# A change to a kernel

A Trainium2 kernel in Tile for eight cores. Each change is traced through the code before it is run; then its result is given, and at the end why.

## The inputs

From the reference program:

~~~python
D_MODEL = 2048
BATCH = 1
SEQ = 256
DEPTH = 2
HEAD_DIM = 128
N_HEADS_TOTAL = D_MODEL // HEAD_DIM
N_HEADS_C = N_HEADS_TOTAL // 4
N_HEADS_A = (N_HEADS_TOTAL - N_HEADS_C) // 2
N_HEADS_B = N_HEADS_TOTAL - N_HEADS_C - N_HEADS_A
DIFF_QK_DIM = HEAD_DIM // 2
WIDTH_A = N_HEADS_A * HEAD_DIM
WIDTH_B = N_HEADS_B * HEAD_DIM
WIDTH_C = N_HEADS_C * HEAD_DIM
MIX_WIDTH = WIDTH_A + WIDTH_B + WIDTH_C
IN_COLS = 3 * WIDTH_A + 3 * WIDTH_B + 2 * WIDTH_C
DILATION_PATTERNS = ((128, 1), (512, 4), (2048, 16))
BLK = 128
CHUNK = 128
ROPE_THETA = 500000.0
ROPE_FRACTION = 4
FFN_DIM = 5632
CONV_WIDTH = 3
EPS = 1e-6
kernel_name = "hybrid_dilated_diff_sgu_convffn"
_first_inputs = setup_float32
_narrow_inputs = setup_float32
~~~

The reference program's inputs, by name, type and shape, before any split over the cores:

~~~text
x: bfloat16 [1, 256, 2048]
norm_mix: bfloat16 [2, 2048]
w_in: bfloat16 [2, 2048, 5632]
lambda_q1: bfloat16 [2, 64]
lambda_k1: bfloat16 [2, 64]
lambda_q2: bfloat16 [2, 64]
lambda_k2: bfloat16 [2, 64]
diff_subln: bfloat16 [2, 128]
sgu_ln_g: bfloat16 [2, 512]
sgu_ln_b: bfloat16 [2, 512]
sgu_w: bfloat16 [2, 4, 128, 128]
sgu_b: bfloat16 [2, 4, 128]
w_out: bfloat16 [2, 2048, 2048]
norm_ffn: bfloat16 [2, 2048]
w_up: bfloat16 [2, 2048, 11264]
conv_w: bfloat16 [2, 3, 11264]
conv_b: bfloat16 [2, 11264]
w_down: bfloat16 [2, 5632, 2048]
norm_final: bfloat16 [2048]
~~~

## The kernel

This version passes the check below. Parts that the changes do not touch are left out, as marked.

~~~python
import math
import numpy as np
import concourse.bass as bass
from concourse import mybir
ALU = mybir.AluOpType
AF = mybir.ActivationFunctionType
AX = mybir.AxisListType
BF = mybir.dt.bfloat16
F32 = mybir.dt.float32
P = 128
NC = 8
D = 2048
S = 256
KT = D // P
# ... lines 15 to 27 left out
def _tables():
    def rope(head_dim):
        rd = head_dim // 4
        inv = 1.0 / (500000.0 ** (np.arange(0, rd, 2, dtype=np.float64) / rd))
        ang = np.arange(S, dtype=np.float64)[:, None] * inv[None, :]
        return np.cos(ang).T, np.sin(ang).T
# ... lines 34 to 56 left out
    mask = -np.concatenate([full[:, :P, :P], full[:, P:, :]], axis=2)
# ... lines 58 to 73 left out
    mf = np.concatenate([mask[kinds], flags], axis=2)
    return trig.astype(np.float32), mf.astype(np.float32)
def kernel(tc, ins, outs):
    import ml_dtypes
    nc = tc.nc
    V, A, G, T, SY = nc.vector, nc.scalar, nc.gpsimd, nc.tensor, nc.sync
# ... lines 80 to 87 left out
    with (
        tc.tile_pool(name="wts", bufs=1) as wts,
        tc.tile_pool(name="cst", bufs=1) as cst,
        tc.tile_pool(name="net", bufs=1) as net,
        tc.tile_pool(name="act", bufs=2) as act,
        tc.tile_pool(name="pacc", bufs=3, space=bass.MemoryType.PSUM) as pacc,
        tc.tile_pool(name="psc", bufs=1, space=bass.MemoryType.PSUM) as psc,
        tc.tile_pool(name="pmi", bufs=3, space=bass.MemoryType.PSUM) as pmi,
    ):
        xtt = wts.tile([P, 2, D], BF, tag="wup", name="xtt")
        xt = [xtt[:, h] for h in range(2)]
        identt = cst.tile([P, P], BF, name="ident")
        A.dma_start(out=identt[:], in_=d_eye[:, :])
        ident = identt[:]
        g0r = cst.tile([16, P], BF, name="g0r")
        A.dma_start(out=g0r[:], in_=ins["norm_mix"][0].rearrange("(k p) -> k p", p=P))
# ... lines 104 to 106 left out
        for i, n in enumerate(("lambda_q1", "lambda_k1", "lambda_q2", "lambda_k2")):
            A.dma_start(out=lamr[:, i], in_=ins[n][:, :])
        A.dma_start(out=rows1[0:2, :], in_=ins["diff_subln"][:, :])
        ctab = cst.tile([P, 2 * S + 2 * P], BF, name="ctab")
        trig, tri = ctab, ctab[:, 2 * S + P : 2 * S + 2 * P]
        mflag = cst.tile([P, 3 * P + 8], F32, name="mflag")
        mask, flag = mflag[:, 0 : 3 * P], mflag[:, 3 * P :]
# ... lines 114 to 126 left out
        w_out, w_up, w_dn = [None] * 2, [None] * 2, [None] * 2
        qoff = ps_ * 256 + (ps_ // 3) * 1536
        koff = qoff + 768 - (ps_ // 6) * 768
        voff = qoff + 1536 - (ps_ // 6) * 1024
        why = "the core index is in range(8)"
        qoff, koff, voff = (
# ... lines 133 to 138 stand in the diff
                    d.ins, o.ins.name,
                    mybir.DependencyInfo(mybir.DependencyClass.Sync, mybir.DependencyReason.DATA),
                    reason="bound the bulk loads in flight",
# ... lines 142 to 148 stand in the diff
                after(d, gate)
            bulk.append(d)
        def load_in(l, gate=None):
            for j, off in ((2, voff), (0, qoff), (1, koff)):
                t = wts.tile([P, KT, 256], BF, name=f"win{j}")
                src = ins["w_in"][l].rearrange("(k p) c -> p k c", p=P)
# ... lines 155 to 218 left out
                G.dma_start(out=rows[CV + 86 : CV + 88, 64 * g : 64 * g + 64], in_=ins["conv_b"][:, bass.ds(o + 640, 64)])
            G.dma_start(out=rows[92:94, :], in_=ins["norm_mix"][1][bass.ds(pg_ * 256, 256)].rearrange("(m p) -> m p", p=P))
            G.dma_start(out=rows[94:96, :], in_=ins["norm_final"][:].rearrange("(m p) -> m p", p=P))
        def ccol(l, j, t):
            if t == 5:
                return CV + (80 + l * 3 + j if j < 3 else 86 + l)
# ... lines 225 to 230 stand in the diff
            load_up(0, g)
        ones = cst.tile([P, P], F32, name="ones")
        V.memset(ones[:], 1.0)
        onesb = cst.tile([P, P], BF, name="onesb")
        V.memset(onesb[:], 1.0)
# ... lines 236 to 243 left out
        mixall = [[net.tile([P, NC, 2, P], BF, name=f"mx{h}") for h in range(2)]] * 2
# ... lines 245 to 252 left out
        ):
            nsem = [0]
            def gather(dst, src):
                s = cc.sems[nsem[0]]
                nsem[0] += 1
                pat = "R p f -> S p R f" if len(src.shape) == 2 else "R p a f -> S p R a f"
                inc = cc.remote_dma_broadcast_einops(dst, src, remote_sem=s, repeat=pat)
                cc.wait_inc(s, inc, acquire=[dst])
            def rscatter(dst, src):
                s = cc.sems[nsem[0]]
                nsem[0] += 1
                inc = cc.remote_dma_broadcast_einops(dst, src, remote_sem=s, rearrange="R p S f -> S p R f")
# ... lines 265 to 269 left out
            def start_x(h):
                A.activation(rsi[0][h][:].rearrange("p c f -> p (c f)"), xt[h], AF.Square, scale=D**-0.5, accum_out=ssq0[h][:])
                for c in range(4):
                    tp = pmi.tile([P, 4, P], BF, name="mi")
                    for i in range(4):
                        k = c * 4 + i
                        T.transpose(tp[:, i], xt[h][:, k * P : (k + 1) * P], ident)
                    V.tensor_tensor(out=gx0[h][:, c * 4 : c * 4 + 4], in0=tp[:], in1=g0[:, c * 4 : c * 4 + 4].unsqueeze(2).broadcast_to([P, 4, P]), op=ALU.mult)
            def own_x():
                for h in range(2):
                    tp = pmi.tile([P, 2, P], BF, name="mi")
                    for i in range(2):
                        T.transpose(tp[:, i], xo[:, h, i * P : (i + 1) * P], ident)
                    V.tensor_copy(out=xs[h][:], in_=tp[:])
# ... lines 284 to 289 left out
            def setup_cols():
                cp = pmi.tile([P, P], BF, name="mi")
                T.transpose(cp[:], rows[:], ident)
# ... lines 293 to 295 left out
            ls = cst.tile([2, 2], F32, name="ls")
            le = cst.tile([2, 2], F32, name="le")
            def setup_lam1():
                lp = cst.tile([2, 2, 64], F32, name="lp")
                V.tensor_tensor(out=lp[:], in0=lamr[:, 0::2], in1=lamr[:, 1::2], op=ALU.mult)
                V.tensor_reduce(out=ls[:], in_=lp[:], axis=AX.X, op=ALU.add)
            def setup_geff():
                for l in range(2):
                    V.tensor_scalar(out=geff[:, l : l + 1], in0=cols1[:, l : 1 + l], scalar1=1.0 - lam_init[l], scalar2=flag[:, 2:3], op0=ALU.mult, op1=ALU.mult)
                V.tensor_scalar(out=geff[:], in0=geff[:], scalar1=flag[:, 3:4], scalar2=flag[:, 5:6], op0=ALU.add, op1=ALU.mult)
            def setup_lam2():
                ld = cst.tile([2, 2], F32, name="ld")
                V.tensor_tensor(out=ld[:, 0:1], in0=le[:, 1:2], in1=le[:, 0:1], op=ALU.subtract)
                dd = cst.tile([2, 2], F32, name="dd")
                V.tensor_scalar(out=dd[:], in0=ident[0:2, 0:2], scalar1=ld[:, 0:1], scalar2=None, op0=ALU.mult)
                lq = pmi.tile([P, 2], F32, name="mi")
                T.matmul(lq[:], ones[0:2, :], dd[:], start=True, stop=True)
                for l in range(2):
                    V.tensor_scalar(out=nlam[:, l : l + 1], in0=lq[:, l : l + 1], scalar1=-lam_init[l], scalar2=flag[:, 2:3], op0=ALU.add, op1=ALU.mult)
            def setup_rows1():
                cp = pmi.tile([P, 32], BF, name="mi")
                T.transpose(cp[:], rows1[:], ident[0:32, 0:32])
                V.tensor_copy(out=cols1[:], in_=cp[:])
            def setup_sgu1(l):
                wp_ = pmi.tile([P, 2, P], BF, name="mi")
                for s in range(2):
                    T.transpose(wp_[:, s], sgw[:, l, s], ident)
                V.tensor_tensor(out=wmT[l][:], in0=wp_[:], in1=tri.unsqueeze(1).broadcast_to([P, 2, P]), op=ALU.mult)
            def setup_sgu2(l):
                ra = pmi.tile([P, 2, 2, P], F32, name="mi")
# ... lines 326 to 332 stand in the diff
            def spin(n, which=1):
                t = psc.tile([P, 2, S], F32, name=f"sc{which}")
                for _ in range(n):
                    T.matmul(t[:, 0, 0:P], onesb[:], ident, start=True, stop=True)
            def warm(fn):
                A.activation(junk[:], ones[:, 0:1], fn)
            def rsqrt(out, x, eps):
                if eps is not None:
                    G.tensor_scalar(out=out, in0=x, scalar1=eps, scalar2=None, op0=ALU.add)
                    x = out
# ... lines 343 to 354 left out
            def diag(r):
                dg = act.tile([P, P], F32, name="dg")
                V.tensor_scalar(out=dg[:], in0=ident, scalar1=r[:], scalar2=None, op0=ALU.mult)
                return dg
            def bcast(dg):
                pr = pmi.tile([P, P], F32, name="mi")
                T.matmul(pr[:], ones[:], dg[:], start=True, stop=True)
                R = act.tile([P, P], F32, name="R", bufs=4)
                V.tensor_copy(out=R[:], in_=pr[:])
                return R
            def rstd_from(sqt):
                tot = act.tile([P, 1], F32, name="tot")
                V.tensor_reduce(out=tot[:], in_=sqt.rearrange("p r o -> p o r"), axis=AX.X, op=ALU.add)
                return rstd_of(tot[:], None)
            kT = [cst.tile([P, 2, S], BF, name="kT")] * 2
            vS = [cst.tile([P, 2, 256], BF, name="vS")] * 2
            ub = [cst.tile([P, 11, S + 2], BF, name=f"ub{l}") for l in range(1)] * 2
# ... lines 372 to 375 left out
            def sumsq(x2):
                pq = pmi.tile([P, 1], F32, name="mi")
                for m in range(2):
                    T.matmul(pq[:], x2[:, m], onesb[:, 0:1], start=(m == 0), stop=(m == 1))
# ... lines 380 to 385 left out
            def send_x(h, gcol, dst, dsq):
# ... lines 387 to 389 left out
                A.activation(x2[:], xs[h][:], AF.Square)
                return x2, dsq
            def send_sq(x2, dsq):
                pq = sumsq(x2)
                sqs = act.tile([P, 1], F32, name="sqs")
                V.tensor_scalar(out=sqs[:], in0=pq[:], scalar1=1.0 / D, scalar2=EPS / NC, op0=ALU.mult, op1=ALU.add)
                gather(dsq[:], sqs[:])
            def xk(l, j, h, k):
                return gx[l][j][h][:, k // 2, k % 2]
            class Mixer:
# ... lines 400 to 403 left out
                def pre(m):
                    l, h = m.l, m.h
                    m.r = rstd_of(ssq0[h][:]) if l == 0 else rstd_from(sq[l][0][h][:])
                def pre1(m):
                    m.dgr = diag(m.r)
                def pre2(m):
                    h = m.h
                    m.R = bcast(m.dgr)
                    m.cr = act.tile([P, 2, P], BF, name="cr")
                    V.tensor_tensor(out=m.cr[:, 0], in0=trig[:, h * P : (h + 1) * P], in1=m.R[:], op=ALU.mult)
                    V.tensor_tensor(out=m.cr[:, 1], in0=trig[:, S + h * P : S + (h + 1) * P], in1=m.R[:], op=ALU.mult)
                def pv_(m, k0=0, k1=KT):
                    if k0 == 0:
                        m.vac = pacc.tile([P, 256], F32, name="acc")
                    for k in range(k0, k1):
                        T.matmul(m.vac[:], xk(m.l, 0, m.h, k), w_in[m.l][2][:, k, :], start=(k == 0), stop=(k == KT - 1))
                def ev(m):
                    m.gv = act.tile([P, 256], F32, name="gv")
                    st = act.tile([P, 2], F32, name="stl")
                    m.gate_v = A.activation(m.gv[:], m.vac[:], AF.Gelu, scale=m.r[:], accum_out=st[:, 0:1])
                    gj = act.tile([P, 256], BF, name="gj")
                    A.activation(gj[:], m.gv[:], AF.Square, scale=512.0**-0.5, accum_out=st[:, 1:2])
                    gather(stat[m.l][m.h][:], st[:])
                def vs(m, eng=None):
                    if eng is None:
                        A.activation(vS[m.l][:, m.h], m.vac[:], AF.Copy, scale=m.r[:])
                    else:
                        V.tensor_scalar(out=vS[m.l][:, m.h], in0=m.vac[:], scalar1=m.r[:], scalar2=None, op0=ALU.mult)
                def pq_(m, c0=0, c1=4, k0=0, k1=KT):
                    for c in range(c0, c1):
                        if c % 2 == 0 and k0 == 0:
                            m.qk[c // 2] = pacc.tile([P, 2, P], F32, name="acc")
                        for k in range(k0, k1):
                            T.matmul(m.qk[c // 2][:, c % 2], w_in[m.l][c // 2][:, k, (c % 2) * P : (c % 2 + 1) * P], xk(m.l, 0, m.h, k), start=(k == 0), stop=(k == KT - 1))
# ... lines 438 to 440 left out
                def gelu_u(m):
                    m.gu = act.tile([P, 2, P], BF, name="gu")
                    A.activation(m.gu[:], m.uR[:], AF.Gelu, scale=flag[:, 4:5])
                def raw(m, part):
                    m.rw = m.__dict__.get("rw", {})
                    m.rw[part] = act.tile([P, 2, P], BF, name="raw", bufs=3)
                    m.gate = A.activation(m.rw[part][:], m.qk[part][:], AF.Copy)
                def rope(m, part):
                    m.rope_a(part)
                    m.rope_b(part)
                def rope_a(m, part):
                    l, raw = m.l, m.rw[part]
                    rot = pmi.tile([P, 2, P], F32, name="mi")
                    T.matmul(rot[:], trig[:, 2 * S : 2 * S + P], raw[:], start=True, stop=True)
                    t1 = act.tile([P, 2, P], BF, name="t1")
                    V.tensor_tensor(out=t1[:], in0=raw[:], in1=m.cr[:, 0:1].broadcast_to([P, 2, P]), op=ALU.mult)
                    t2 = act.tile([P, 2, P], BF, name="t2")
                    V.tensor_tensor(out=t2[:], in0=rot[:], in1=m.cr[:, 1:2].broadcast_to([P, 2, P]), op=ALU.mult)
                    m.t12 = t1, t2
                def rope_b(m, part):
                    l = m.l
                    t1, t2 = m.t12
                    if part == 1:
                        V.tensor_tensor(out=kT[l][:, :, m.hs], in0=t1[:], in1=t2[:], op=ALU.add)
                        return
                    qr = act.tile([P, 2, P], BF, name="qr")
                    V.tensor_tensor(out=qr[:], in0=t1[:], in1=t2[:], op=ALU.add)
                    m.qm = act.tile([P, 2, 2, P], BF, name="qm")
# ... lines 469 to 495 stand in the diff
                    tp = pmi.tile([P, 2, 2, P], F32, name="mi")
                    pT = act.tile([P, 2, 2, P], BF, name="pT")
                    m.pT = pT
                    for s in range(2):
                        V.reciprocal(out=rl[:, 2 * s : 2 * s + 2], in_=m.sl[:, 2 * s : 2 * s + 2])
                        A.activation(m.dg[:, 2 * s], ident, AF.Copy, scale=rl[:, 2 * s : 2 * s + 1])
                        V.tensor_scalar(out=m.dg[:, 2 * s + 1], in0=ident, scalar1=rl[:, 2 * s + 1 : 2 * s + 2], scalar2=nlam[:, l : l + 1], op0=ALU.mult, op1=ALU.mult)
                        for kb in range(h + 1):
                            for j in range(2):
                                T.matmul(tp[:, s, kb], m.E[:, s, j, kb * P : (kb + 1) * P], m.dg[:, 2 * s + j], start=(j == 0), stop=(j == 1))
                    m.tp = tp
                def tr2(m):
# ... lines 508 to 511 left out
                    else:
                        A.activation(pT[:, 1, 0 : h + 1], tp[:, 1, 0 : h + 1], AF.Copy)
                def pv1(m, dve=False):
                    h, l = m.h, m.l
                    o = pmi.tile([P, 2, P], F32, name="mi")
                    for s in range(2):
                        for kb in range(h + 1):
                            T.matmul(o[:, s], m.pT[:, s, kb], vS[l][:, kb, s * P : (s + 1) * P], start=(kb == 0), stop=(kb == h))
                    os_ = act.tile([P, 2], F32, name="os")
                    oj = act.tile([P, 2, P], BF, name="oj")
                    for s in range(2):
                        if dve:
# ... lines 524 to 527 left out
                            V.tensor_tensor_reduce(
                                out=oj[:, s], in0=o[:, s], in1=o[:, s], scale=1.0, scalar=0.0,
                                op0=ALU.mult, op1=ALU.add, accum_out=os_[:, s : s + 1],
                            )
                        else:
                            A.activation(oj[:, s], o[:, s], AF.Square, accum_out=os_[:, s : s + 1])
# ... lines 534 to 536 left out
                def pv2(m):
                    o, orr = m.o, m.orr
                    V.tensor_scalar(out=orr[:], in0=orr[:], scalar1=flag[:, 6:7], scalar2=flag[:, 3:4], op0=ALU.mult, op1=ALU.add)
                    m.on = act.tile([P, 2, P], BF, name="on")
                    V.tensor_scalar(out=m.on[:, 0], in0=o[:, 0], scalar1=orr[:, 0:1], scalar2=None, op0=ALU.mult)
                    V.tensor_scalar(out=m.on[:, 1], in0=o[:, 1], scalar1=orr[:, 1:2], scalar2=None, op0=ALU.mult)
                def ln1(m):
                    l, h = m.l, m.h
                    st = stat[l][h]
                    ms = act.tile([P, 4], F32, name="ms")
                    V.tensor_tensor(out=ms[:, 0:2], in0=st[:, 6], in1=st[:, 7], op=ALU.add)
                    V.tensor_scalar(out=ms[:, 2:3], in0=ms[:, 0:1], scalar1=-1.0 / 512, scalar2=None, op0=ALU.mult)
                    V.scalar_tensor_tensor(out=ms[:, 3:4], in0=ms[:, 2:3], scalar=ms[:, 2:3], in1=ms[:, 1:2], op0=ALU.mult, op1=ALU.subtract)
                    V.tensor_scalar(out=ms[:, 3:4], in0=ms[:, 3:4], scalar1=-1.0, scalar2=0.0, op0=ALU.mult, op1=ALU.max)
                    vr = act.tile([P, 1], F32, name="vr")
                    rsqrt(vr[:], ms[:, 3:4], EPS)
                    m.ms, m.vr = ms, vr
                def ln2(m):
                    ms, vr = m.ms, m.vr
                    m.vh = act.tile([P, 256], BF, name="vh")
                    V.tensor_scalar(out=m.vh[:], in0=m.gv[:], scalar1=ms[:, 2:3], scalar2=vr[:], op0=ALU.add, op1=ALU.mult)
                def y(m):
                    l = m.l
                    yp = pmi.tile([P, 2, P], F32, name="mi")
                    for s in range(2):
                        T.matmul(yp[:, s], m.vh[:, s * P : (s + 1) * P], wmT[l][:, s], start=True, stop=True)
                    m.yp = yp
                def yc_(m):
                    m.yc_a()
                    m.yc_b()
                def yc_a(m):
                    l, yp = m.l, m.yp
                    m.yc = act.tile([P, 2, P], F32, name="yc")
                    for s in range(2):
                        V.scalar_tensor_tensor(out=m.yc[:, s], in0=yp[:, s], scalar=cols1[:, 2 + 2 * l + s : 3 + 2 * l + s], in1=BT[l][:, s], op0=ALU.mult, op1=ALU.add)
# ... lines 572 to 580 stand in the diff
            def outproj(l, h):
                acc = pacc.tile([P, 2, P], F32, name="acc")
                for m in range(2):
                    for k in range(KT):
                        T.matmul(acc[:, m], w_out[l][:, k, m * P : (m + 1) * P], mixall[l][h][:, k // 2, k % 2], start=(k == 0), stop=(k == KT - 1))
                return acc
            def outsend(l, h, acc):
                V.tensor_tensor(out=xs[h][:], in0=xs[h][:], in1=acc[:], op=ALU.add)
                return send_x(h, 88 + 2 * l, gx[l][1][h], sq[l][1][h])
            PAIRS = [(0, 6), (1, 7), (2, 8), (3, 9), (4, 10), (5,)]
            class Ffn:
                def __init__(m, l, h):
                    m.l, m.h, m.acc, m.c, m.m1 = l, h, {}, {}, {}
                def pre(m):
                    m.r = rstd_from(sq[m.l][1][m.h][:])
                    m.gate0 = m.r.made
                def pre1(m):
                    m.dgr = diag(m.r)
                def pre2(m):
                    m.R = bcast(m.dgr)
                def mm(m, p, i0=0, i1=2):
                    l, h = m.l, m.h
                    if i0 == 0:
                        m.acc[p] = pacc.tile([P, 2, P], F32, name="acc")
                    acc = m.acc[p]
                    for i, t in list(enumerate(PAIRS[p]))[i0:i1]:
                        o = t * P if t < 6 else 768 + (t - 6) * P
                        for k in range(KT):
                            T.matmul(acc[:, i], w_up[l][:, k, o : o + P], xk(l, 1, h, k), start=(k == 0), stop=(k == KT - 1))
                def ev1(m, p):
                    l, h = m.l, m.h
                    u, R, lo, pr, acc = ub[l], m.R, h * P, PAIRS[p], m.acc[p]
# ... lines 613 to 616 left out
                    V.tensor_tensor(out=ut[:, :, 2 + lo : 2 + lo + P], in0=acc[:, 0:n], in1=R[:].unsqueeze(1).broadcast_to([P, n, P]), op=ALU.mult)
                    for i, t in enumerate(pr):
                        w = lambda j: cols[:, ccol(l, j, t) : ccol(l, j, t) + 1]
                        A.activation(c[:, i], u[:, t, lo + 2 : lo + 2 + P], AF.Identity, bias=w(3), scale=w(2))
                        A.activation(m1[:, i], u[:, t, lo + 1 : lo + 1 + P], AF.Copy, scale=w(1))
                    m.m1[p] = m1
                def ev1b(m, p):
                    l, h = m.l, m.h
                    u, lo, pr, c, m1 = ub[l], h * P, PAIRS[p], m.c[p], m.m1[p]
                    n = len(pr)
                    for i, t in enumerate(pr):
                        w = lambda j: cols[:, ccol(l, j, t) : ccol(l, j, t) + 1]
                        V.scalar_tensor_tensor(out=c[:, i], in0=u[:, t, lo : lo + P], scalar=w(0), in1=c[:, i], op0=ALU.mult, op1=ALU.add)
                    V.tensor_tensor(out=c[:, 0:n], in0=c[:, 0:n], in1=m1[:, 0:n], op=ALU.add)
                    m.gate = A.activation(c[:, 2], c[:, 0], AF.Tanh, scale=0.5)
                def ev2(m, p):
                    h, c = m.h, m.c[p]
                    V.scalar_tensor_tensor(out=c[:, 2], in0=c[:, 2], scalar=1.0, in1=c[:, 0], op0=ALU.add, op1=ALU.mult)
                    if p < 5:
# ... lines 636 to 642 stand in the diff
                        if q in (1, 2):
                            accs[q] = psc.tile([P, 2, S], F32, name=f"sc{q - 1}")[:].rearrange("p a (b f) -> p (a b) f", b=2)
                        else:
                            accs[q] = pacc.tile([P, 4, P], F32, name="acc")[:]
                    for i in range(4):
                        ct = q * 4 + i
                        for k in ks:
                            T.matmul(accs[q][:, i], wdn[:, k, ct * P : (ct + 1) * P], hb[h][:, k], start=(i == 0 and k == 0), stop=(i == 3 and k == 5))
                def evac(q):
                    if q % 2 == 0:
                        A.activation(rsi[l][h][:, q * 4 : q * 4 + 4], accs[q], AF.Copy)
                    else:
# ... lines 655 to 660 stand in the diff
                    filler()
                for q in range(3):
                    mms(q, (4, 5))
                    evac(q)
                if filler2 is not None:
                    filler2()
# ... lines 667 to 669 left out
            def sum_send(l, h):
                sm = pacc.tile([P, 2, P], F32, name="acc")
                for r in range(NC):
                    T.matmul(sm[:].rearrange("p m f -> p (m f)"), ident, rso[l][h][:, r].rearrange("p m f -> p (m f)"), start=(r == 0), stop=(r == NC - 1))
                V.tensor_tensor(out=xs[h][:], in0=xs[h][:], in1=sm[:], op=ALU.add)
                return send_x(h, 92, gx[1][0][h], sq[1][0][h])
# ... lines 676 to 681 left out
            def fin_xs(h, ms):
                sm = pacc.tile([P, len(ms), P], F32, name="acc")
                for i, m in enumerate(ms):
                    T.matmul(sm[:, i], xs[h][:, m], identF[:], start=(i == 0), stop=False)
                return sm
            fin_part = act.tile([P, 2], F32, name="fpart")
            def fin_send(h, ms, sm, last):
                n = len(ms)
                for r in range(NC):
                    for i, m in enumerate(ms):
                        blk = rso[1][h][:, r, m] if h == 0 else rso[1][h][:].rearrange("p r m f -> p (r m) f")[:, m * NC + r]
                        T.matmul(sm[:, i], blk, ident, start=False, stop=(r == NC - 1 and i == n - 1))
                smf = sm[:].rearrange("p m f -> p (m f)")
# ... lines 695 to 697 left out
                A.activation(jk[:, 0:n].rearrange("p m f -> p (m f)"), smf, AF.Square, scale=D**-0.5, accum_out=part)
                V.tensor_tensor(out=fs[:, 0 : 64 * n].bitcast(BF), in0=smf, in1=grow[:, ms[0] * P : (ms[0] + n) * P], op=ALU.mult)
                if last:
                    if n == 2:
                        V.tensor_scalar(out=fs[:, 64 * n : 64 * n + 1], in0=part, scalar1=EPS / NC, scalar2=None, op0=ALU.add)
                    else:
                        V.tensor_scalar(out=fs[:, 64 * n : 64 * n + 1], in0=part, scalar1=fin_part[:, 0:1], scalar2=EPS / NC, op0=ALU.add, op1=ALU.add)
                gather(fin_view(h, ms[0]).bitcast(F32), fs[:, 0 : 64 * n + (1 if last else 0)])
            def final_out(h):
# ... lines 707 to 715 left out
                for c, eng in ((0, SY), (1, A)):
# ... lines 717 to 720 left out
            def down_last(filler):
                h, l, accs = 1, 1, {}
                cts = [[0, 2, 4, 6], [8, 10, 12, 14], [1, 3, 5, 7], [9, 11, 13, 15]]
                def mms(q, ks):
                    if q not in accs:
                        if q in (1, 2):
                            accs[q] = psc.tile([P, 2, S], F32, name=f"sc{q - 1}")[:].rearrange("p a (b f) -> p (a b) f", b=2)
                        else:
                            accs[q] = pacc.tile([P, 4, P], F32, name="acc")[:]
                    for i, ct in enumerate(cts[q]):
                        for k in ks:
                            T.matmul(accs[q][:, i], wdn[:, k, ct * P : (ct + 1) * P], hb[h][:, k], start=(i == 0 and k == 0), stop=(i == 3 and k == 5))
# ... lines 733 to 739 left out
                filler()
# ... lines 741 to 743 left out
                A.activation(rsi[l][h][:, 0:4], accs[0], AF.Copy)
# ... lines 745 to 748 left out
                A.activation(rsi[l][h][:, 8:12], accs[2], AF.Copy)
                mms(3, range(6))
                V.tensor_copy(out=rsi[l][h][:, 12:14], in_=accs[3][:, 0:2])
                A.activation(rsi[l][h][:, 14:16], accs[3][:, 2:4], AF.Copy)
                half(1)
            a, b = Mixer(0, 0), Mixer(0, 1)
# ... lines 755 to 767 stand in the diff
                    b.pre()
                    a.ev()
                    a.vs()
                    b.pre1()
                    b.pv_()
                    a.pre2()
                    b.ev()
                    b.vs()
                    load_rows()
                    a.pq_(0, 1)
                    b.pre2()
                    a.pq_(1, 2)
                    a.raw(0)
                    a.eu()
                    a.gelu_u()
                    b.pq_(0, 1)
                    a.rope(0)
                    b.pq_(1, 2)
# ... lines 786 to 828 stand in the diff
                    o0 = outproj(0, 0)
# ... lines 830 to 840 stand in the diff
                    f0.pre1()
                    f0.mm(1, 0, 1)
# ... lines 843 to 914 stand in the diff
                f0.ev2(1)
# ... lines 916 to 921 stand in the diff
                f0.ev1b(3)
                f0.ev2(2)
                f0.mm(5)
                f0.ev1(5)
# ... lines 926 to 946 stand in the diff
                f1.mm(3)
                f1.ev1(3)
                f1.ev1b(2)
                if l == 0:
                    load_up(1, 1)
                f1.mm(4)
                f1.ev1(4)
                f1.ev1b(3)
                if l == 0:
                    q0 = sum_send(l, 0)
                f1.ev2(2)
                f1.mm(5)
# ... lines 959 to 966 stand in the diff
                if l == 0:
# ... lines 968 to 993 stand in the diff
                        fin_send(0, (0, 1), sm, True)
                    down_last(fin0)
                    sa = fin_xs(1, (0,))
                    sb = fin_xs(1, (1,))
                    final_out(0)
# ... lines 999 to 1001 left out
~~~

## The check

Each version is built for the chip and then run in the instruction-level simulator with its race detector on. The run must end, and the outputs must be finite and agree with the reference within bounds. A version can fail by a data race, a semaphore race, a deadlock, NaN or inf, wrong values, a read of memory that it has not written, or a refusal by the build. The simulator fills memory that was never written with NaN and refuses most reads of bytes that still belong to an earlier tile. Tile gives a tile its slot at its first write; tiles of one tag take their slots in the order in which the code first writes them, while other ready work may be reordered; a deadlock over slots is found when the kernel is built.

## Change 1, to the kernel above

~~~diff
--- before.py
+++ after.py
@@ -133,6 +133,7 @@
             nc.s_assert_within(SY.snap(v), 0, 5632 - 256, skip_runtime_bounds_check_because=why) for v in (qoff, koff, voff)
         )
         bulk = []
+        inflight = [4]
         def after(d, *others):
             for o in others:
                 tc.add_manual_dep(
@@ -142,7 +143,7 @@
                 )
         def pull(out, in_, gate=None):
             d = SY.dma_start(out=out, in_=in_)
-            lag = 4 if len(bulk) < 16 else 3
+            lag = inflight[0]
             if len(bulk) >= lag:
                 after(d, bulk[-lag])
             if gate is not None:
@@ -225,6 +226,7 @@
             g, t = (0, t) if t < 5 else (1, t - 6)
             return CV + 40 * g + ((l * 3 + j) * 5 + t if j < 3 else 30 + l * 5 + t)
         load_xo()
+        inflight[0] = 3
         load_out(0)
         load_sgw(1)
         for g in range(3):
@@ -326,7 +328,7 @@
                 T.matmul(ra[:, 0], onesb[:], wmT[l][:], start=True, stop=True)
                 T.matmul(ra[:, 1], onesb[0:1, :], sgb[:, l], start=True, stop=True)
                 rb = cst.tile([P, 2, P], F32, name="rb")
-                A.activation(rb[:], ra[:, 1], AF.Copy)
+                V.tensor_copy(out=rb[:], in_=ra[:, 1])
                 for s in range(2):
                     V.scalar_tensor_tensor(out=BT[l][:, s], in0=ra[:, 0, s], scalar=cols1[:, 6 + 2 * l + s : 7 + 2 * l + s], in1=rb[:, s], op0=ALU.mult, op1=ALU.add)
             junk = cst.tile([P, 1], F32, name="junk")
@@ -469,27 +471,32 @@
                     V.tensor_scalar(out=m.qm[:, 0], in0=qr[:], scalar1=flag[:, 0:1], scalar2=None, op0=ALU.mult)
                     V.tensor_scalar(out=m.qm[:, 1], in0=qr[:], scalar1=flag[:, 1:2], scalar2=None, op0=ALU.mult)
                 def sc(m):
+                    m.sc_mm()
+                    m.sc_t(0)
+                    m.sc_t(1)
+                def sc_mm(m):
                     nk, l = m.nk, m.l
-                    mk = mask[:, 0:P] if m.h == 0 else mask[:, P:]
-                    mx = act.tile([P, 4], F32, name="mx")
+                    m.mx = act.tile([P, 4], F32, name="mx")
                     m.E = act.tile([P, 2, 2, S], BF, name="E", bufs=1)
                     m.sl = act.tile([P, 4], F32, name="sl")
                     m.dg = act.tile([P, 4, P], BF, name="pdg")
-                    scs = []
+                    m.scs = []
                     for s in range(2):
                         sc = psc.tile([P, 2, S], F32, name=f"sc{s}")
                         for j in range(2):
                             T.matmul(sc[:, j, 0:nk], m.qm[:, j, s], kT[l][:, s, 0:nk], start=True, stop=True)
-                        scs.append(sc)
-                    for s in range(2):
-                        sm = act.tile([P, 2, S], F32, name="sm")
-                        for j in range(2):
-                            i = 2 * s + j
-                            m.gate_sc = V.tensor_tensor_reduce(
-                                out=sm[:, j, 0:nk], in0=scs[s][:, j, 0:nk], in1=mk, scale=1.0, scalar=3.0e38,
-                                op0=ALU.add, op1=ALU.min, accum_out=mx[:, i : i + 1],
-                            )
-                            A.activation(m.E[:, s, j, 0:nk], sm[:, j, 0:nk], AF.Exp, scale=-1.0, bias=mx[:, i : i + 1], accum_out=m.sl[:, i : i + 1])
+                        m.scs.append(sc)
+                def sc_t(m, s):
+                    nk = m.nk
+                    mk = mask[:, 0:P] if m.h == 0 else mask[:, P:]
+                    sm = act.tile([P, 2, S], F32, name="sm")
+                    for j in range(2):
+                        i = 2 * s + j
+                        V.tensor_tensor_reduce(
+                            out=sm[:, j, 0:nk], in0=m.scs[s][:, j, 0:nk], in1=mk, scale=1.0, scalar=3.0e38,
+                            op0=ALU.add, op1=ALU.min, accum_out=m.mx[:, i : i + 1],
+                        )
+                        A.activation(m.E[:, s, j, 0:nk], sm[:, j, 0:nk], AF.Exp, scale=-1.0, bias=m.mx[:, i : i + 1], accum_out=m.sl[:, i : i + 1])
                 def tr(m):
                     h, l = m.h, m.l
                     rl = act.tile([P, 4], F32, name="rl")
@@ -572,9 +579,14 @@
                 def yc_b(m):
                     V.tensor_tensor(out=m.yc[:], in0=m.yc[:], in1=m.gu[:], op=ALU.mult)
                 def join(m):
-                    op_ = pmi.tile([P, 2, P], BF, name="mi")
+                    m.join_t()
+                    m.join_s()
+                def join_t(m):
+                    m.op_ = pmi.tile([P, 2, P], BF, name="mi")
                     for s in range(2):
-                        T.transpose(op_[:, s], m.on[:, s], ident)
+                        T.transpose(m.op_[:, s], m.on[:, s], ident)
+                def join_s(m):
+                    op_ = m.op_
                     mx_ = act.tile([P, 2, P], BF, name="mix")
                     V.scalar_tensor_tensor(out=mx_[:], in0=op_[:], scalar=geff[:, m.l : m.l + 1], in1=m.yc[:], op0=ALU.mult, op1=ALU.add)
                     gather(mixall[m.l][m.h][:], mx_[:])
@@ -636,7 +648,7 @@
                         V.tensor_tensor(out=hb[h][:, p], in0=c[:, 2], in1=c[:, 1], op=ALU.mult)
                     else:
                         V.tensor_tensor(out=hb[h][0:64, 5], in0=c[0:64, 2], in1=c[64:128, 0], op=ALU.mult)
-            def down(l, h, filler=None, filler2=None):
+            def down(l, h, filler=None, filler2=None, filler0=None):
                 accs = {}
                 def mms(q, ks):
                     if q not in accs:
@@ -655,6 +667,8 @@
                         V.tensor_copy(out=rsi[l][h][:, q * 4 : q * 4 + 4], in_=accs[q])
                 for q in range(3):
                     mms(q, range(3))
+                if filler0 is not None:
+                    filler0()
                 for q in range(3):
                     mms(q, (3,))
                 if filler is not None:
@@ -755,13 +769,16 @@
             for l in range(2):
                 f0, f1 = Ffn(l, 0), Ffn(l, 1)
                 if l == 0:
-                    warm(AF.Gelu)
+                    warm(AF.Exp)
                     g0p = pmi.tile([P, 16], BF, name="mi")
                     T.transpose(g0p[:], g0r[:], ident[0:16, 0:16])
                     V.tensor_copy(out=g0[:], in_=g0p[:])
+                    setup_lam1()
+                    A.activation(le[:], ls[:], AF.Exp)
+                    warm(AF.Gelu)
                     start_x(0)
                     a.pre()
-                    setup_lam1()
+                    setup_lam2()
                     a.pre1()
                     a.pv_()
                     start_x(1)
@@ -786,43 +803,47 @@
                     b.raw(0)
                     b.eu()
                     b.gelu_u()
+                    setup_rows1()
+                    setup_sgu1(0)
+                    warm(AF.Exp)
                     a.pq_(2, 3)
-                    b.rope(0)
+                    setup_sgu2(0)
+                    setup_geff()
                     a.ln1()
                     a.pq_(3, 4)
                     a.raw(1)
-                    A.activation(le[:], ls[:], AF.Exp)
-                    setup_rows1()
-                    setup_sgu1(0)
-                    b.ln1()
-                    setup_geff()
                     a.rope(1)
                     b.pq_(2, 3)
                     a.sc()
-                    setup_sgu2(0)
-                    setup_lam2()
+                    b.rope_a(0)
                     a.ln2()
                     b.pq_(3, 4)
+                    b.rope_b(0)
                     a.y()
                     a.tr()
                     b.raw(1)
                     a.tr2()
+                    b.rope_a(1)
                     a.pv1()
-                    b.rope_a(1)
                     b.rope_b(1)
                     a.yc_()
-                    spin(8)
+                    spin(4)
+                    b.sc_mm()
+                    b.ln1()
+                    a.pv2()
+                    spin(6)
+                    a.join_t()
+                    b.sc_t(0)
+                    a.join_s()
+                    b.sc_t(1)
+                    own_x()
                     b.ln2()
-                    a.pv2()
-                    a.join()
-                    b.sc()
-                    own_x()
                     b.y()
                     setup_cols()
                     G.memset(wdn[64:128, 5, :], 0.0)
                     A.activation(identF[:], ident, AF.Copy)
-                    spin(30)
                     b.yc_()
+                    spin(10)
                     b.tr()
                     warm(AF.Tanh)
                     b.tr2()
@@ -830,11 +851,11 @@
                     q0 = outsend(0, 0, o0)
                     b.pv1()
                     send_sq(*q0)
-                    spin(20)
+                    spin(16)
                     b.pv2()
                     b.join()
                     setup_sgu1(1)
-                    spin(10)
+                    spin(6)
                     f0.mm(0)
                     f0.pre()
                     load_dn(l, gate=f0.gate0)
@@ -843,72 +864,77 @@
                     f0.pre2()
                     f0.mm(1, 1, 2)
                     setup_sgu2(1)
+                    f0.ev1(0)
+                    f0.mm(2)
+                    f0.ev1(1)
+                    f0.ev1b(0)
                 else:
                     b = Mixer(1, 1)
-                    spin(4)
                     a.rope(1)
                     spin(6)
                     a.sc()
+                    a.ln1()
+                    b.pv_(0, 6)
                     a.ln2()
-                    b.pv_(0, 4)
-                    a.y()
-                    b.pv_(4, 10)
                     a.tr()
-                    a.yc_a()
-                    b.pv_(10, 13)
+                    b.pv_(6, 10)
                     a.tr2()
                     a.pv1()
-                    b.pre()
-                    a.yc_b()
-                    b.pre1()
-                    b.pv_(13, 16)
-                    b.pre2()
+                    a.y()
+                    a.yc_()
+                    b.pv_(10, 16)
                     b.pq_(0, 1)
                     a.pv2()
+                    a.join()
+                    b.pre()
+                    b.pre1()
+                    b.pq_(1, 2, 0, 8)
+                    b.pre2()
                     b.ev()
-                    a.join()
-                    b.pq_(1, 2)
+                    b.pq_(1, 2, 8, 16)
                     b.raw(0)
                     b.eu()
                     b.gelu_u()
+                    warm(AF.Exp)
                     b.pq_(2, 3)
                     b.rope(0)
+                    b.vs(V)
                     o0 = outproj(1, 0)
                     q0 = outsend(1, 0, o0)
                     b.pq_(3, 4)
                     b.raw(1)
-                    warm(AF.Exp)
                     send_sq(*q0)
                     b.rope(1)
-                    b.vs(V)
+                    b.ln1()
                     spin(6)
                     b.sc()
-                    b.ln1()
+                    b.ln2()
+                    b.y()
                     f0.mm(0)
-                    b.ln2()
+                    b.yc_()
+                    f0.mm(1, 0, 1)
                     b.tr()
                     f0.pre()
                     load_dn(l, gate=f0.gate0)
                     b.tr2()
-                    f0.mm(1, 0, 1)
-                    b.y()
+                    f0.mm(1, 1, 2)
+                    f0.pre1()
                     b.pv1()
-                    f0.pre1()
-                    b.yc_()
-                    f0.mm(1, 1, 2)
                     f0.pre2()
+                    f0.ev1(0)
+                    f0.mm(2)
                     b.pv2()
                     b.join()
-                f0.ev1(0)
-                f0.mm(2)
-                f0.ev1(1)
-                f0.ev1b(0)
+                    f0.ev1(1)
+                    f0.ev1b(0)
+                    f0.mm(3)
                 o1 = outproj(l, 1)
                 q1 = outsend(l, 1, o1)
                 f0.ev1b(1)
                 f0.ev2(0)
                 f0.ev1(2)
-                f0.mm(3)
+                if l == 0:
+                    f0.mm(3)
                 fold_up(l)
                 f0.ev1(3)
                 f0.ev1b(2)
@@ -916,6 +942,7 @@
                 f0.mm(4)
                 send_sq(*q1)
                 if l == 0:
+                    inflight[0] = 2
                     load_in(1)
                     load_out(1)
                 f0.ev1(4)
@@ -926,21 +953,22 @@
                 f0.ev1b(4)
                 f0.ev2(3)
                 f1.mm(0)
-                f1.pre()
                 f0.ev1b(5)
                 f0.ev2(4)
+                f1.pre()
+                f0.ev2(5)
                 f1.pre1()
-                f0.ev2(5)
                 f1.mm(1)
-                f1.pre2()
                 if l == 0:
                     load_up(1, 0)
-                f1.ev1(0)
-                f1.ev1(1)
-                f1.ev1b(0)
-                f1.ev1b(1)
-                f1.ev2(0)
-                down(l, 0)
+                def fill0():
+                    f1.pre2()
+                    f1.ev1(0)
+                    f1.ev1(1)
+                    f1.ev1b(0)
+                    f1.ev1b(1)
+                    f1.ev2(0)
+                down(l, 0, filler0=fill0)
                 f1.mm(2)
                 f1.ev1(2)
                 f1.ev2(1)
@@ -959,8 +987,6 @@
                 f1.ev1(5)
                 f1.ev1b(4)
                 f1.ev2(3)
-                if l == 0:
-                    send_sq(*q0)
                 f1.ev1b(5)
                 f1.ev2(4)
                 f1.ev2(5)
@@ -968,26 +994,28 @@
                     load_up(1, 2)
                     a = Mixer(1, 0)
                     def fill():
-                        a.pv_()
+                        warm(AF.Gelu)
+                        a.pv_(0, 4)
+                    def fill2():
                         a.pre()
                         a.pre1()
-                        warm(AF.Gelu)
-                    down(l, 1, filler=fill, filler2=a.pre2)
-                    a.pq_(0, 1)
+                    down(l, 1, filler0=lambda: send_sq(*q0), filler=fill, filler2=fill2)
+                    a.pv_(4, 16)
+                    a.pre2()
                     a.ev()
                     a.vs()
+                    a.pq_(0, 1)
                     a.pq_(1, 2)
                     a.raw(0)
                     a.eu()
                     a.gelu_u()
                     warm(AF.Exp)
+                    q1 = sum_send(l, 1)
                     a.pq_(2, 3)
                     a.rope(0)
-                    q1 = sum_send(l, 1)
+                    send_sq(*q1)
                     a.pq_(3, 4)
                     a.raw(1)
-                    send_sq(*q1)
-                    a.ln1()
                 else:
                     def fin0():
                         sm = fin_xs(0, (0, 1))
~~~

### Trace

1. The diff, hunk by hunk.
   - `inflight = [4]`, `lag = inflight[0]`, then 3 before `load_out(0)` and 2 before `load_in(1)`: lag of the SY bulk loads.
   - `setup_sgu2`: `rb` is evacuated by V instead of A, from a `pmi` bank.
   - `sc` is split into `sc_mm` (tags `mx`, `E`, `sl`, `pdg`, `sc0`, `sc1`) and `sc_t(s)` (tag `sm`); `gate_sc` goes.
   - `join` is split into `join_t` (`mi`) and `join_s` (`mix`, `gather`).
   - `down` gains `filler0`.
   - Layer 0 start: `setup_lam1`, the `le` Exp and `setup_lam2` come earlier.
   - Layer 0 mixer: rows1, sgu1, sgu2, geff earlier; b's ropes shifted; `b.sc_mm` and `b.sc_t` spread around `spin(6)` and a's join.
   - Layer 1 mixer: `pv_` and `pq_` in new pieces, `b.vs(V)` earlier, `f0.mm(3)` ahead of `outproj`.
   - FFN: `f1.pre2` to `f1.ev2(0)` move into `fill0`; `send_sq(*q0)` moves into `filler0`.
   - Layer 1 entry: `a.pv_` split 0–4 and 4–16, `a.pre` in `filler2`, `sum_send(l, 1)` earlier, `a.ln1` later.

2. Lag. Load n waits on `bulk[-lag]`, always an earlier load: with lag 4, load 4 waits on load 0; with lag 2, load n on n−2. Every added edge points backwards along the SY order. `if len(bulk) >= lag` guards the index. No cycle arises from these edges.

3. `V.tensor_copy(out=rb[:], in_=ra[:, 1])`: one PSUM input, fp32, output `[P, 2, P]` in SBUF. Legal. The following `scalar_tensor_tensor` reads `ra[:, 0, s]` from PSUM and `rb` from SBUF, still one tensor from PSUM.

4. Early lambda setup. `lamr` is loaded on A's queue before any of this; `ls` comes from `setup_lam1`, `le` from the Exp, and `setup_lam2` follows both. `ones` and `ident` are set earlier. `setup_lam2` also reads `flag[:, 2:3]`. Is `mflag` loaded by then? The tile is declared just before left-out lines, and its load is not printed. In the old order the first printed read of `flag` was `a.gelu_u()`, after `load_rows()`, so the old code alone does not settle it. What `load_rows` prints concerns `rows`. No printed line puts the `mflag` load there; this stays a small residue.

5. Layer 0 setup order. `setup_rows1` writes `cols1` before `setup_sgu2(0)` reads `cols1[:, 6:8]` and `setup_geff` reads `cols1[:, 0:2]`. `setup_sgu1(0)` writes `wmT[0]` before `setup_sgu2(0)` uses it. `BT[0]` and `geff` are first read in `a.yc_()` and `a.join_s()`, both later. `nlam` is written before `a.tr`. All written first.

6. `mi` slots (3), layer 0. `a.y` holds `yp`; `a.tr` takes `tp`, freed by `a.tr2`; `b.rope_a(1)` takes `rot`, freed by its `t2`; `a.pv1` takes `o`. The peak is `yp`, `rot`, `o`: three. `a.yc_` frees `yp`, `a.pv2` frees `o`, `join_t` takes `op_`, and `a.join_s` frees it before `own_x` takes two short-lived tiles. Then `b.y` holds `yp` beside `cp` of `setup_cols`. No fourth live tile is needed.

7. `act` tags. `raw` has 3 slots: a0, b0, a1, then b1 reuses a0 after `a.rope(0)`. `qm`: a, then b, two slots. `t1`/`t2`: b's `t12` from part 0 is consumed by `b.rope_b(0)` before `b.rope_a(1)` replaces it. `E` has one slot: b's first write is in `b.sc_t(0)`, after `a.tr` in code order, and a.E's readers do not depend on b. Fits.

8. `spin(6)` stands between `b.sc_mm()` and `b.sc_t(1)`. `psc` has `bufs=1`, and `spin` opens a tile `sc1`, the tag that `b.scs[1]` holds. Does this lock? The spin's first matmul needs b's `sc1` released, which needs the V reads in `b.sc_t(1)`. In code order V has `a.join_s` before `b.sc_t(1)`, and `a.join_s` needs `a.join_t` on T, written behind the spin. If T were emitted strictly in code order, that would be a cycle.

9. Testing step 8: the order fixed for slots is per tag. Tag `sc1` runs b's scores, then the spin, which agrees with the dependency. `a.join_t` uses tag `mi`, reads `m.on` and `ident`, and touches nothing of the spin's. While the spin has no slot, `join_t` is ready and may be placed first. Then `join_s`, `b.sc_t(1)`, release, spin. Nothing in `b.sc_t(1)` (`scs[1]`, mask, `sm`, `mx`, `E`) reads the spin's tile, and `E` waits only on `a.tr`. Under per-tag order there is no cycle; the spin merely runs late and loses its warming use. The next sc1 tile, `spin(10)`, follows it.

10. Layer 1 entry, `acc` slots (3). `down(0, 1)`: `accs[0]` in `pacc`, `accs[1]` and `accs[2]` in `psc`; `a.vac` opens in `fill`; `accs[3]` is a third at most. `filler0` uses `sumsq`, tag `mi`. `a.pv_(4, 16)` continues the group with `start=(k == 0)` false, in its own bank. `a.r` is made in `filler2`, after `send_sq` in `filler0` has filled `sq[1][0][0]`, and before `a.ev`. Then qk0, the sum tile and qk1, with earlier tiles already read. Sound.

11. `fill0` in `down(l, 0)`: `f1.mm(0)`, `f1.mm(1)` and `accs[0]` are exactly three `acc` tiles; the filler's `ev1(0)` and `ev1(1)` free two. `accs[3]` falls in the left-out tail; a slot is free for it. `f1.ev2(0)` writes `hb[1]`, while `down(l, 0)` reads `hb[0]`.

12. Layer 1 mixer. `b.vac` and qk0 are live through `b.pq_(1, 2, 0, 8)`; c = 1 opens no tile, and k runs 0–7 then 8–15 with one start and one stop. `b.pre` precedes `b.ev`. qk1 opens with `b.vac` live and qk0 read: room. `b.vs(V)` writes `vS[:, 1]`, while `a.pv1` reads only `kb = 0`. At `o1`: mm(1) is freed by `f0.ev1(1)`, mm(2) and mm(3) are live, `o1` is third and freed by `outsend`; only then mm(4). Exactly three.

13. `mi` in layer 1: `a.pv1` holds `o`, `a.y` takes `yp` and `a.yc_` frees it, `b.pre2` comes after `a.join`. For b, `o` is held across the `bcast` tile of `f0.pre2`. At most two or three.

14. Semaphores. Each `gather` takes `cc.sems[nsem[0]]` once; the calls are moved, not added or removed, and every core traces the same order. `a.ln1` in layer 1 still follows the `a.ev` gather of `stat`. `mixall` for layer 1 is written after `outproj(0, ·)` in code, as before.

15. Removed name: `gate_sc` has no reader in any printed line; a use in left-out text cannot be seen. `m.scs`, `m.mx` and `m.op_` are set before their reads.

16. Weighing. The riskiest access is the spin's `sc1` tile opened while b's scores wait; it closes because `a.join_t` uses `mi` and can be placed ahead. The `acc` count of exactly three around `o1` also closes, with the release in `outsend`. Residues are the unseen load of `mflag` and any unseen use of `gate_sc`. The forecast is a pass.

Verdict before the run: it passes the check (chance of passing: 75 in 100).

### Result

The version deadlocked.

~~~text
concourse.bass_interp.DeadlockException: Deadlock detected!
Tile sc1_699 (needed by I-700, InstMatmult from kernel.py::338) is waiting for a slot of tag 'sc1' (without tag= or offset=, a tile's tag is its name) of pool 'psc' (bufs=1); all of that tag's slots are held by sc1_684.
If the tiles on a line above must be live at the same time, raise bufs= for their tag or give some of them another tag.
Core 0, ins I-701, InstMatmult from kernel.py::338 deadlocked waiting for instruction I-700, InstMatmult from kernel.py::338 to start in instruction I-701
Core 0, ins I-702, InstMatmult from kernel.py::338 deadlocked waiting for instruction I-701, InstMatmult from kernel.py::338 to start in instruction I-702
Core 0, ins I-707, InstMatmult from kernel.py::587 deadlocked waiting for instruction I-705, InstMatmult from kernel.py::338 to start in instruction I-707
Core 0, ins I-708, InstMatmult from kernel.py::587 deadlocked waiting for instruction I-707, InstMatmult from kernel.py::587 to start in instruction I-708
Core 0, ins I-715, InstTensorScalarPtr from kernel.py::591 deadlocked waiting for instruction I-707, InstMatmult from kernel.py::587 to complete in instruction I-715
Core 0, ins I-715, InstTensorScalarPtr from kernel.py::591 deadlocked waiting for instruction I-708, InstMatmult from kernel.py::587 to complete in instruction I-715
Core 0, ins I-716, InstRemoteDMABroadcastHostgenTriggerAnt from kernel.py::261 deadlocked waiting for instruction I-715, InstTensorSc
~~~

## Trying a fix

Step 8 of the trace found it: sc1_684 is `b.scs[1]`, sc1_699 is `spin(6)`, I-700 to I-705; `join_t`, I-707 and I-708, waits behind on T, and I-715, `join_s`, waits for it. I-716's line is cut. The spin must precede `b.sc_mm()`; other printed spins follow the reads.

~~~diff
--- before.py
+++ after.py
@@ -828,9 +828,8 @@
                     b.rope_b(1)
                     a.yc_()
-                    spin(4)
+                    spin(10)
                     b.sc_mm()
                     b.ln1()
                     a.pv2()
-                    spin(6)
                     a.join_t()
                     b.sc_t(0)
~~~

All ten warming matmuls now use `sc1` after a's scores are read and before b's scores take it. Behind `b.sc_mm()` T goes straight to `join_t`, so `join_s` and `b.sc_t(1)` can follow. No tile is added; one spin tile goes. What remains is a second fault hidden behind this one: the early read of `flag` in `setup_lam2`, or an order in left-out lines. The printed slot counts hold, so a pass is more likely. Chance of passing: 77 in 100.

The patched version passed the check.

The run confirms that the `sc1` cycle is gone and that no second fault shows in the check; the patched version was not run on a chip. The patch cures the fault by moving the six spin matmuls from between `b.sc_mm()` and `a.join_t()` to before `b.sc_mm()`. "The spin must precede `b.sc_mm()`" is too strong: by the code it could also stand after `b.sc_t(1)`, behind the reads, which no run tested.

## Why change 1 failed

The deciding rule comes from the message and the code: where `tc.manual_schedule()` makes each engine issue its instructions in the order written, as a left-out line of this kernel does, a first write that waits for a slot also holds back the later instructions of its engine, here the tensor engine, and the release lay behind one of them. On the vector engine `b.sc_t(1)` is written behind `a.join_s()`, which closes the cycle; this last leg is read from the printed order, since the message is cut before it. Before the change, `b.sc()` held the scores and their readers together, with no spin between.

On a chip this fault has no form, since no program is built.

On a chip. The build stops while the instructions are being ordered, so no program exists and nothing reaches a chip.

The trace in hindsight. Step 8 reached the cycle; step 9 closed it wrongly: "While the spin has no slot, `join_t` is ready and may be placed first." That turned "other ready work may be reordered" into a certainty that it would be. Step 9 also concluded "Under per-tag order there is no cycle", although a per-tag order is only one of the constraints; the order of each engine's queue, which `tc.manual_schedule()` fixes in this kernel, is another.

The printed order was enough to keep the fault open: `b.sc_mm()`, `spin(6)`, `a.join_t()`, `b.sc_t(0)`, `a.join_s()`, `b.sc_t(1)`, with `bufs=1` on `psc`.

Step 16 repeats the error by calling this access closed. Its residues, `mflag` and `gate_sc`, are not what the message reports, and the patched version passed with both left as they were.

To carry over. When a change inside a `tc.manual_schedule()` region puts a tile's first write between the writes and the reads of an earlier tile in the same single-slot tag, check whether those reads wait, through each engine's code order, on work written behind the new tile's first write on the engine that makes that write. There, permission to reorder ready work does not close such a cycle.
